# A change to a kernel

A Trainium2 kernel in raw Bass. Each change is traced through the code before it is run; then its result is given, and at the end why.

## The inputs

From the reference program:

~~~python
D_MODEL = 1024
BATCH = 1
SEQ = 1024
DEPTH = 1
DEC_BATCH = 8
DEC_SEQ = 8
PAST_LEN = 4096
PAGE_SIZE = 128
N_META = 16
MLA_HEADS = 8
MLA_Q_RANK = 256
MLA_KV_RANK = 128
MLA_NOPE = 64
MLA_ROPE = 32
MLA_V = 64
MLA_WIDTH = MLA_HEADS * MLA_V
MLA_SCALE = (MLA_NOPE + MLA_ROPE) ** -0.5
ROPE_THETA = 10000.0
Q_BLOCK = 128
HG_HEADS = 4
HG_DK = 128
HG_DV = 128
HG_WIDTH = HG_HEADS * HG_DV
HG_CHUNK = 64
N_EXPERTS = 64
TOP_K = 8
D_EXPERT = 256
D_SHARED = 256
ROUTED_SCALE = 2.5
MOE_BLOCK = 128
NORM_EPS = 1e-6
ALPHA = (2.0 * DEPTH) ** 0.25
BETA = (8.0 * DEPTH) ** -0.25
IN_SPLITS = (MLA_Q_RANK, MLA_KV_RANK, MLA_ROPE, HG_HEADS * HG_DK, HG_HEADS * HG_DK,
             HG_WIDTH, HG_WIDTH, D_MODEL, D_MODEL)
D_IN = MLA_Q_RANK + MLA_KV_RANK + MLA_ROPE + 2 * HG_HEADS * HG_DK + 2 * HG_WIDTH + 2 * D_MODEL
kernel_name = 'hybrid_mla_hgrn2_moe_step'
~~~

The reference program's inputs, by name, type and shape:

~~~text
x_prompt: float32 [1, 1024, 1024]
x_sample: float32 [8, 8, 1024]
cache_mla_ckv: float32 [1, 320, 128, 128]
cache_mla_krope: float32 [1, 320, 128, 32]
state_hgrn: float32 [1, 8, 4, 128, 128]
page_table: int32 [8, 32]
meta_tokens: float32 [16, 1024]
hg_lb_logits: float32 [2, 512]
w_in: float32 [1, 1024, 4512]
q_norm: float32 [1, 256]
kv_norm: float32 [1, 128]
w_uq: float32 [1, 256, 768]
w_uk: float32 [1, 128, 8, 64]
w_uv: float32 [1, 128, 8, 64]
hg_norm: float32 [1, 128]
w_br_mla: float32 [1, 512, 1024]
w_br_hg: float32 [1, 512, 1024]
w_out: float32 [1, 1024, 1024]
ln1_g: float32 [1, 1024]
ln1_b: float32 [1, 1024]
router_w: float32 [1, 1024, 64]
router_bias: float32 [1, 64]
w_exp_gate: float32 [1, 64, 1024, 256]
w_exp_up: float32 [1, 64, 1024, 256]
w_exp_down: float32 [1, 64, 256, 1024]
w_sh_gate: float32 [1, 1024, 256]
w_sh_up: float32 [1, 1024, 256]
w_sh_down: float32 [1, 256, 1024]
ln2_g: float32 [1, 1024]
ln2_b: float32 [1, 1024]
~~~

## The kernel

This version passes the check below. Parts that the changes do not touch are left out, as marked.

~~~python
import concourse.bass as bass
from concourse import mybir
from contextlib import ExitStack
import numpy as np
F32 = mybir.dt.float32
F32R = mybir.dt.float32r
BF16 = mybir.dt.bfloat16
I32 = mybir.dt.int32
ALU = mybir.AluOpType
ACT = mybir.ActivationFunctionType
AX = mybir.AxisListType
DM, SEQ, N_META, SAMPLES, NEW, PAST, PAGE = 1024, 1024, 16, 8, 8, 4096, 128
HEADS, NOPE, ROPE, VDIM, QRANK, CKV = 8, 64, 32, 64, 256, 128
HGH, HGD = 4, 128
# ... lines 15 to 20 left out
TP = N_META + SEQ
TS = SAMPLES * NEW
T = TP + TS
NT = -(-T // 128)
LAST = T - 128 * (NT - 1)
TAIL = TP - 128 * (NT - 1)
# ... lines 27 to 29 left out
C_Q, C_KV, C_KR = 0, QRANK, QRANK + CKV
C_HQ = C_KR + ROPE
C_HF = C_HQ + HGH * HGD
# ... lines 33 to 44 left out
def rows(i):
    return 128 if i < NT - 1 else LAST
class Arena:
    def __init__(self, tensor, words):
        self.tensor, self.words, self.at = tensor, words, 0
    def take(self, *shape):
        n = int(np.prod(shape))
        v = self.tensor[:, self.at:self.at + n]
        self.at += n
        assert self.at <= self.words, (self.at, self.words)
        if len(shape) == 2:
            v = v.rearrange("p (a b) -> p a b", a=shape[0])
        if len(shape) == 3:
            v = v.rearrange("p (a b c) -> p a b c", a=shape[0], b=shape[1])
        if len(shape) == 4:
            v = v.rearrange("p (a b c d) -> p a b c d", a=shape[0], b=shape[1], c=shape[2])
        return v
class Steps:
    def __init__(self, eng, sem):
        self.eng, self.sem, self.n = eng, sem, 0
# ... lines 65 to 73 left out
def stage_latents(nc, S, I, O):
    arena, split, PS = S.arena, S.split, S.psum
# ... lines 76 to 95 left out
    sem = S.sem
# ... lines 97 to 99 left out
    full, act_free, dve_free = sem("l_full"), sem("l_actf"), sem("l_dvef")
# ... lines 101 to 103 left out
    row_banks = [(S.ckv_rows, CKV, 0, 4, 128), (S.ckv_rows, CKV, 4, 4, 128), (S.ckv_rows, CKV, 8, 1, LAST),
                 (S.kr_rows, ROPE, 0, 8, 128), (S.kr_rows, ROPE, 8, 1, LAST)]
# ... lines 106 to 161 left out
    def _(pe):
        def split_product(t, n, g, out):
# ... lines 164 to 170 left out
            ins.then_inc(full, 1)
        def product(out, pairs):
            for j, (w, v) in enumerate(pairs):
                ins = pe.matmul(out, w, v, start=(j == 0), stop=(j == len(pairs) - 1))
            ins.then_inc(full, 1)
        for t, (kind, n, a) in enumerate(order):
# ... lines 177 to 190 left out
            elif kind == "uk":
# ... lines 192 to 195 left out
                ins.then_inc(full, 1)
# ... lines 197 to 200 left out
            elif kind == "rows":
                pe.wait_ge(c_ready, 9)
                pe.wait_ge(kr_ready, NCH)
                dst, w, first, m, p = row_banks[a]
                src = S.ckvT if w == CKV else S.krT[0:ROPE]
                for i in range(first, first + m):
                    ins = pe.transpose(bank(t)[0:p, w * (i - first):w * (i - first + 1)], src[:, 128 * i:128 * i + p], S.ident[0:w, 0:w])
                ins.then_inc(full, 1)
            elif kind == "lat":
                await_free(pe, place["qn", NCH - 1, 2 * a + 1])
                await_free(pe, place["uk", 0, a])
                for h in range(4 * a, 4 * a + 4):
                    ins = pe.matmul(bank(t)[:, LAST * (h % 4):LAST * (h % 4 + 1)], ukT[0:NOPE, h], S.qh[0:NOPE, h, T - LAST:T],
                                    start=True, stop=True)
                ins.then_inc(full, 1)
    @block.scalar
    def _(act):
        def round_x(q):
            act.wait_ge(raw_in[q % RING], 16 * (q // RING + 1))
            if q == 8:
                act.wait_ge(full, place["kr", 0, 0] + 1)
# ... lines 222 to 230 left out
        for t, (kind, n, a) in enumerate(order):
# ... lines 232 to 237 left out
            act.wait_ge(full, t + 1)
# ... lines 239 to 255 left out
            elif kind == "lat":
                act.copy(S.qlat[:, 4 * a:4 * a + 4].rearrange("p h t -> p (h t)"), out[:, 0:4 * LAST]).then_inc(act_free, 1)
            elif kind == "rows":
                dst, w, first, m, p = row_banks[a]
                act.copy(dst[0:p, first:first + m], bank(t)[0:p, 0:w * m].rearrange("p (i c) -> p i c", c=w)).then_inc(act_free, 1)
    @block.vector
    def _(dve):
# ... lines 263 to 277 left out
        for t, (kind, n, a) in enumerate(order):
# ... lines 279 to 281 left out
            dve.wait_ge(full, t + 1)
# ... lines 283 to 311 left out
def stage_prompt_attention(nc, S, I, O):
    arena, PS, sem = S.arena, S.psum, S.sem
# ... lines 314 to 330 left out
    K = NOPE + ROPE
    at, last_in, waits_for, turn = [], [None] * 4, [], 0
# ... lines 333 to 344 left out
    unit(("k", 0, 0), "A")
# ... lines 346 to 348 left out
    for step in range(2, U + 4):
        if step >= 5 and step % 2:
            unit(("f", (step - 5) // 2), "A")
# ... lines 352 to 354 left out
        for c in parts(w):
            unit(("p", w, c), "A" if c == 0 else "DA"[w % 2])
        if w % 16 == 8 and w + 8 < U:
            unit(("k", w // 16 + 1, 0), "A")
# ... lines 359 to 361 left out
    def await_copy(eng, name):
        done = sum(1 for other, n in number.items() if n <= number[name] and engine_of[other] == engine_of[name])
        eng.wait_ge(copied_act if engine_of[name] == "A" else copied_dve, done)
# ... lines 365 to 373 left out
    def _(sp):
# ... lines 375 to 377 left out
        full = 128 * (NT - 1)
        for dst, dsts, src in ((O[2], O[5], S.ckv_rows), (O[3], O[6], S.kr_rows)):
            sp.dma_start(v(dst)[0:full].rearrange("(i p) c -> p i c", p=128), src[:, 0:NT - 1]).then_inc(kv_out, 16)
            sp.dma_start(v(dst)[full:TP], src[0:TAIL, NT - 1]).then_inc(kv_out, 16)
            sp.dma_start(w(dsts), src[TAIL:LAST, NT - 1]).then_inc(kv_out, 16)
        sp.wait_ge(kv_out, 6 * 16)
    @block.gpsimd
    def _(pool):
        for h in range(2, HEADS):
            pool.wait_ge(kr_ready, h)
            pool.tensor_copy(kh[NOPE:K, h], S.krT[0:ROPE, 0:128 * QT]).then_inc(kr_ready, 1)
        pool.wait_ge(kr_ready, HEADS)
        own = Steps(pool, picked)
        def pick(w):
            if w < 8:
                p, e = w // 2, w % 2
                c = TAIL + NEW * w
                own.link(pool.tensor_copy(S.qs_c[:, p, 64 * e:64 * (e + 1)].rearrange("p (h t) -> p h t", h=HEADS), S.qlat[:, :, c:c + NEW]))
            elif w == 8:
                own.link(pool.tensor_copy(S.qt_c.rearrange("p (h t) -> p h t", h=HEADS), S.qlat[:, :, 0:TAIL]))
            elif w < 17:
                h = w - 9
                own.link(pool.tensor_copy(S.qt_r[0:ROPE, TAIL * h:TAIL * (h + 1)], S.qh[NOPE:K, h, T - LAST:T - LAST + TAIL]))
            elif w < 49:
                h, p = (w - 17) // 4, (w - 17) % 4
                c = T - LAST + TAIL + 2 * NEW * p
                dst = S.qs_r[0:ROPE, p].rearrange("p (e h t) -> p e h t", e=2, h=HEADS)[:, :, h]
                own.link(pool.tensor_copy(dst, S.qh[NOPE:K, h, c:c + 2 * NEW].rearrange("p (e t) -> p e t", e=2)))
# ... lines 406 to 413 left out
    def _(pe):
# ... lines 415 to 423 left out
        def scores(w):
# ... lines 425 to 435 left out
            for c in parts(w):
                n = min(512, span(w) - 512 * c)
                diag = i // 4 == c
                ins = pe.matmul(PS[:, at[w] + c, 0:n], S.qh[0:K, h, 128 * i:128 * (i + 1)], kh[0:K, h, 512 * c:512 * c + n],
# ... lines 440 to 452 left out
        def values(m):
# ... lines 454 to 462 left out
            for j in range(i + 1):
                for e in range(2):
                    h = 2 * p + e
                    ins = pe.matmul(PS[VDIM * e:VDIM * (e + 1), 6, 0:128], vr[:, j, VDIM * h:VDIM * (h + 1)],
                                    pT[:, (2 * m + e) % 4, 128 * j:128 * (j + 1)], start=(j == 0), stop=(j == i), skip_group_check=True)
# ... lines 468 to 508 left out
    def _(act):
        act.copy(kh[NOPE:K, 0], S.krT[0:ROPE, 0:128 * QT]).then_inc(kr_ready, 1)
        act.copy(kh[NOPE:K, 1], S.krT[0:ROPE, 0:128 * QT]).then_inc(kr_ready, 1)
        take_keys(act, act.copy, 0, 0)
        for step in range(U + 4):
# ... lines 514 to 526 left out
            if 2 <= step < U + 2:
                w = step - 2
                for c in parts(w):
                    if engine_of[("p", w, c)] == "A":
# ... lines 531 to 567 left out
    arena.at = mark
def stage_sample_attention(nc, S, I, O):
    arena, PS, sem = S.arena, S.psum, S.sem
    mark = arena.at
    GROUPS = PAST // 512
    PAIRS, HB = SAMPLES // 2, GROUPS // 2
    STEPS = 2 * PAIRS
    REST = LAST
# ... lines 576 to 580 left out
    pR = probs[:, 1, 0:PAIRS * REST].rearrange("p (n c) -> p n c", n=PAIRS)
    qr4 = arena.take(PAIRS, 128)
    oX = arena.take(HEADS, LAST)
    oP, oR, oC = arena.take(2, 128), arena.take(PAIRS, 128), arena.take(2, 128)
    smask_b, tmask_b = krT[:, 0, 0:PAIRS * REST // 2].bitcast(BF16), krT[:, 1, 0:TAIL // 2].bitcast(BF16)
    NM, LS, W = arena.take(PAIRS, 3), arena.take(PAIRS, 3), arena.take(PAIRS, 3)
    nM, Lsum = arena.take(PAIRS), arena.take(PAIRS)
# ... lines 588 to 590 left out
    smask, tmask = kT.rearrange("p a b -> p (a b)")[:, 0:PAIRS * REST], kT.rearrange("p a b -> p (a b)")[:, 512:512 + TAIL]
# ... lines 592 to 601 left out
    for j in range(3):
        unit(("tail", j), "AD"[j % 2])
# ... lines 604 to 621 left out
    def await_copy(eng, name):
        done = sum(1 for other, n in number.items() if n <= number[name] and engine_of[other] == engine_of[name])
        eng.wait_ge(copied_act if engine_of[name] == "A" else copied_dve, done)
# ... lines 625 to 627 left out
    def take_unit(eng, copy, name, dst, src):
        eng.wait_ge(turned, number[name] + 1)
        copy(dst, src).then_inc(copied_act if engine_of[name] == "A" else copied_dve, 1)
# ... lines 631 to 640 left out
    def _(sp):
# ... lines 642 to 645 left out
        for a in range(2):
            for hf in range(2):
                sp.wait_ge(past_in[a][hf], 64 * (PAIRS // 2))
        S.inputs_in = [S.keep(f"h_r{q}") for q in range(3)]
# ... lines 650 to 652 left out
    def _(pool):
# ... lines 654 to 671 left out
        for n in range(2, PAIRS):
# ... lines 673 to 675 left out
    def _(pe):
# ... lines 677 to 694 left out
        def scores(k):
# ... lines 696 to 700 left out
            for e in range(2):
                for y in range(HB):
                    pe.matmul(PS[64 * e:64 * (e + 1), y], qr4[ROPE * y:ROPE * (y + 1), n, 64 * e:64 * (e + 1)],
                              krT[ROPE * y:ROPE * (y + 1), e], start=True, stop=False, skip_group_check=True)
            for y in range(HB):
                for e in range(2):
                    await_copy(pe, ("kc", k, y, e))
                for e in range(2):
                    ins = pe.matmul(PS[64 * e:64 * (e + 1), y], S.qs_c[:, n, 64 * e:64 * (e + 1)], kT[:, 2 * y + e],
                                    start=False, stop=True, skip_group_check=True)
# ... lines 711 to 719 left out
        def values(k):
# ... lines 721 to 725 left out
            for y in range(HB):
                await_copy(pe, ("p", k, y))
                for r in range(4):
                    for e in range(2):
                        ins = pe.matmul(PS[64 * e:64 * (e + 1), 7, 0:CKV], pT[:, y, 128 * r + 64 * e:128 * r + 64 * (e + 1)],
                                        past_c[:, s, e * GROUPS + HB * hf + y, CKV * r:CKV * (r + 1)],
                                        start=(y == 0 and r == 0), stop=(y == HB - 1 and r == 3), skip_group_check=True)
            ins.then_inc(pv_done, 1)
        def turn_out(n):
            name = ("o", n)
            pe.wait_ge(pair_ready, n + 1)
            await_bank(pe, name)
            pe.transpose(PS[:, bank(name), 0:128], oC[:, n % 2], S.ident).then_inc(turned, 1)
        pe.wait_ge(bf_ready, 2)
        for g in range(3):
            n = 512 if g < 2 else TAIL
            pe.matmul(PS[:, g, 0:n], S.qt_c, S.ckvT[:, 512 * g:512 * g + n], start=True, stop=False)
        for n in range(PAIRS):
            pe.matmul(PS[:, 3, REST * n:REST * (n + 1)], S.qs_c[:, n], S.ckvT[:, T - REST:T], start=(n == 0), stop=False, skip_group_check=True)
        for g in range(3):
            n = 512 if g < 2 else TAIL
            pe.matmul(PS[:, g, 0:n], S.qt_r[0:ROPE], S.krT[0:ROPE, 512 * g:512 * g + n], start=False, stop=g < 2)
        for n in range(PAIRS):
            pe.matmul(PS[:, 3, REST * n:REST * (n + 1)], S.qs_r[0:ROPE, n], S.krT[0:ROPE, T - REST:T], start=False, stop=False, skip_group_check=True)
        pe.matmul(PS[:, 2, 0:TAIL], S.ident_b, tmask_b, start=False, stop=True).then_inc(tail_full, 1)
        pe.matmul(PS[:, 3, 0:PAIRS * REST], S.ident_b, smask_b, start=False, stop=True, skip_group_check=True).then_inc(rest_full, 1)
        pe.wait_ge(tail_exp, 1)
        for j in range(3):
            name = ("tail", j)
            for r in range(4 if j < 2 else 1):
                m = 128 if j < 2 else TAIL
                ins = pe.transpose(PS[0:m, bank(name), 128 * r:128 * (r + 1)], probs[:, 0, 512 * j + 128 * r:512 * j + 128 * r + m], S.ident)
            ins.then_inc(turned, 1)
        pe.wait_ge(rest_exp, PAIRS)
        await_bank(pe, ("rest",))
        for n in range(PAIRS):
            ins = pe.transpose(PS[0:REST, bank(("rest",)), 128 * n:128 * (n + 1)], pR[:, n], S.ident)
        ins.then_inc(turned, 1)
        for j in range(3):
            await_copy(pe, ("tail", j))
            for r in range(4 if j < 2 else 1):
                m = 128 if j < 2 else TAIL
# ... lines 768 to 770 left out
        for n in range(PAIRS):
            ins = pe.matmul(PS[:, 3, CKV * n:CKV * (n + 1)], pT[0:REST, 3, 128 * n:128 * (n + 1)], S.ckv_rows[0:REST, NT - 1],
                            start=(n == 0), stop=(n == PAIRS - 1), skip_group_check=True)
# ... lines 774 to 780 left out
        for k in range(STEPS + 1):
# ... lines 782 to 789 left out
            if k in (4, 6):
                turn_out((k - 4) // 2)
        turn_out(2)
        turn_out(3)
        await_copy(pe, ("o", 3))
        for h in range(HEADS):
            ins = pe.matmul(PS[VDIM * (h % 2):VDIM * (h % 2 + 1), 0, LAST * (h // 2):LAST * (h // 2 + 1)],
# ... lines 797 to 799 left out
    def _(act):
        act.wait_ge(tail_maxed, 1)
        act.activation(probs[:, 0, 0:1024 + TAIL], PS[:, 0:3].rearrange("p b c -> p (b c)")[:, 0:1024 + TAIL], ACT.Exp, bias=tail_nm,
                       accum_out=tail_sum).then_inc(tail_exp, 1)
        act.wait_ge(rest_maxed, 1)
        for n in range(PAIRS):
            act.activation(pR[:, n], PS[:, 3, REST * n:REST * (n + 1)], ACT.Exp, bias=NM[:, n, 2:3], accum_out=LS[:, n, 2:3]).then_inc(rest_exp, 1)
        for j in (0, 2):
            m, w = (128, 512) if j < 2 else (TAIL, 128)
            take_unit(act, act.copy, ("tail", j), pT[0:m, j, 0:w], PS[0:m, bank(("tail", j)), 0:w])
# ... lines 810 to 846 left out
    def _(dve):
# ... lines 848 to 854 left out
        dve.tensor_reduce(tail_nm, PS[:, 0:3].rearrange("p b c -> p (b c)")[:, 0:1024 + TAIL], AX.X, ALU.max, negate=True).then_inc(tail_maxed, 1)
        dve.wait_ge(rest_full, 1)
        dve.tensor_reduce(NM[:, :, 2], PS[:, 3, 0:PAIRS * REST].rearrange("p (n c) -> p n c", n=PAIRS), AX.X, ALU.max, negate=True).then_inc(rest_maxed, 1)
        dve.wait_ge(tail_exp, 1)
        own.did(dve.reciprocal(tail_sum, tail_sum))
        take_unit(dve, dve.tensor_copy, ("tail", 1), pT[:, 1], PS[:, bank(("tail", 1))])
# ... lines 861 to 864 left out
        take_unit(dve, dve.tensor_copy, ("tail_o",), oX[:, :, 0:TAIL], PS[:, bank(("tail_o",)), 0:128].rearrange("p (h t) -> p h t", h=HEADS))
# ... lines 866 to 877 left out
        def join(n):
            dve.wait_ge(exp_done, HB * (2 * n + 2))
            dve.wait_ge(rest_exp, PAIRS)
# ... lines 881 to 893 left out
        def take_out(n):
            name = ("o", n)
            dve.wait_ge(turned, number[name] + 1)
            for e in range(2):
                c = TAIL + 2 * NEW * n + NEW * e
# ... lines 899 to 919 left out
        dve.tensor_copy(S.mlaT[:, :, 128 * (NT - 1):T], PS[:, 0, 0:4 * LAST].rearrange("p (a t) -> p a t", a=4)).then_inc(m_done, 1)
    S.close(block)
    arena.at = mark
def stage_recurrence_inputs(nc, S, I, O):
    arena, split, PS, sem = S.arena, S.split, S.psum, S.sem
    HI, LO = 0, 1
    PRODUCTS = ((HI, HI), (HI, LO), (LO, HI))
    GROUPS = 2 * HGH
# ... lines 928 to 968 left out
    def _(pe):
        for g in range(2):
            for i in range(NT):
                u = NT * g + i
                if u >= 4:
                    first = u - 4
                    pe.wait_ge(row_free[first // NT], first % NT + 1)
# ... lines 976 to 1085 left out
def stage_recurrence(nc, S, I, O):
    arena, PS, sem = S.arena, S.psum, S.sem
    mark = arena.at
    LV, LC = 7, 5
    FULL = NT - 1
    PAIRS = FULL // 2
    NB = 1 + SAMPLES
    samp, state = arena.take(SAMPLES, HGH, HGD), arena.take(HGH, HGD)
# ... lines 1094 to 1100 stand in the diff
    hg = arena.take(2, HGH * 128)
    ms = arena.take(2, HGH)
    carrier = arena.take(18)
    mask_words = arena.take(LC * HGH * 32 // 4).bitcast(I32)
    masks = mask_words.bitcast(mybir.dt.uint8).rearrange("p (l h t) -> p l h t", l=LC, h=HGH)
    QZ = arena.take(HGH, NB, LAST)
    KZ = arena.take(3, HGH * 128)
    bmask = arena.take(NB)
# ... lines 1109 to 1116 stand in the diff
    partial = sem("r_part")
    kr_full, kr_copied, o_full, u_full, s_ready = sem("r_krf"), sem("r_krc"), sem("r_of"), sem("r_uf"), sem("r_sr")
    squared, ms_ready, rooted, rinv_ready, hg_ready, t_full, t_copied = (sem("r_" + x) for x in ("sq", "ms", "rt", "ri", "hg", "tf", "tc"))
    kz_ready, state_out = sem("r_kz"), S.keep("r_out")
    S.state_out, S.merge_in = state_out, [S.keep(f"m_r{j}") for j in range(3)]
    def h3(v, n=128):
        return v.rearrange("p (h t) -> p h t", h=HGH)[:, :, 0:n]
    def c3(v):
        return v.rearrange("p (h t) -> p h t", h=HGH)
# ... lines 1126 to 1129 left out
    def _(sp):
        sp.dma_start(mask_words, I["c_levels"]).then_inc(consts, 16)
        sp.dma_start(eye.rearrange("p h t -> p (h t)"), I["c_eye4"]).then_inc(consts, 16)
        sp.dma_start(bmask[0:LAST], I["c_blocks"]).then_inc(consts, 16)
# ... lines 1134 to 1136 left out
        sp.wait_ge(s_ready, FULL + NB)
# ... lines 1138 to 1140 left out
    def _(pool):
        pool.memset(state.rearrange("p h v -> p (h v)"), 0.0).then_inc(zeroed, 1)
        pool.memset(A.rearrange("p b h t -> p (b h t)"), 0.0).then_inc(zeroed, 1)
        pool.memset(AL.rearrange("p h t -> p (h t)"), 0.0).then_inc(zeroed, 1)
        pool.memset(QZ.rearrange("p h b t -> p (h b t)"), 0.0).then_inc(zeroed, 1)
        def grow_keys(c, l):
# ... lines 1147 to 1155 stand in the diff
            pool.tensor_tensor(kk[:, :, 0], kk[:, :, 0], tt[:, :, 1:2].to_broadcast([128, m, half]), ALU.mult).then_inc(k_grown[b], 1)
        for p in range(PAIRS):
            for l in range(1, LV + 1):
# ... lines 1159 to 1190 stand in the diff
                for h in range(HGH):
                    for g in (0, 64):
                        at = 128 * h + g
                        ins = pe.matmul(PS[g:g + 32, 7, 128 * b + 32 * h:128 * b + 32 * (h + 1)], K[:, s, at:at + 32], Q[:, s, at + 32:at + 64],
# ... lines 1195 to 1210 stand in the diff
                ins = pe.transpose(PS[0:n, 4, 128 * h:128 * (h + 1)], K[:, c % 4, 128 * h:128 * h + n], S.ident)
            ins.then_inc(kr_full, 1)
        def outputs(c):
            b = c % 2
            pe.wait_ge(seven_out, c + 1)
            if c:
# ... lines 1217 to 1221 left out
            for h in range(HGH):
                cols = slice(128 * h, 128 * (h + 1))
                pe.matmul(PS[:, 2 + b, cols], A[:, b, h], S.hrows[:, c, cols], start=True, stop=False)
                ins = pe.matmul(PS[:, 2 + b, cols], Q[:, c % 4, cols], state[:, h], start=False, stop=True)
            ins.then_inc(o_full, 1)
            pe.wait_ge(kr_copied, c + 1)
            for h in range(HGH):
                cols = slice(128 * h, 128 * (h + 1))
                ins = pe.matmul(PS[:, 5, cols], KR[:, b, cols], S.hrows[:, c, cols], start=True, stop=True)
            ins.then_inc(u_full, 1)
        def turn_out(c, n=128):
            pe.wait_ge(hg_ready, c + 1)
            if c:
                pe.wait_ge(t_copied, c)
# ... lines 1236 to 1269 stand in the diff
        pe.wait_ge(s_ready, c)
        pe.wait_ge(hg_ready, c - 1)
        pe.wait_ge(qz_ready, NB)
        pe.wait_ge(samp_in, 16)
        for h in range(HGH):
            cols = slice(128 * h, 128 * (h + 1))
            pe.matmul(PS[0:n, 2, cols], AL[0:n, h], S.hrows[0:n, FULL, cols], start=True, stop=False)
# ... lines 1277 to 1279 left out
        for b in range(NB):
            pe.wait_ge(kz_ready, b + 1)
            if b >= 2:
                pe.wait_ge(s_ready, FULL + b - 1)
            for h in range(HGH):
                cols = slice(128 * h, 128 * (h + 1))
                ins = pe.matmul(PS[:, (5, 7)[b % 2], cols], KZ[0:n, b % 3, cols], S.hrows[0:n, FULL, cols], start=True, stop=True)
            ins.then_inc(u_full, 1)
        turn_out(FULL, n)
    @block.scalar
    def _(act):
        def bring(c, n=128):
# ... lines 1292 to 1298 stand in the diff
            act.copy(h3(Q[:, c % 4], n), S.hq[:, :, cols])
            act.copy(h3(TL[0][:, b], n), S.hf[:, :, cols])
            act.activation(h3(K[:, c % 4], n), S.hf[:, :, cols], ACT.Copy, bias=1.0, scale=-1.0).then_inc(in_ready, 1)
        def keep_k(c, n=128):
            act.wait_ge(kr_full, c + 1)
            if c >= 2:
                act.wait_ge(u_full, c - 1)
            act.copy(KR[0:n, c % 2], PS[0:n, 4]).then_inc(kr_copied, 1)
        def squares(c, n=128):
            b = c % 2
            act.wait_ge(o_full, c + 1)
            for h in range(HGH):
                ins = act.activation(hg[0:n, b, 128 * h:128 * (h + 1)], PS[0:n, 2 + b, 128 * h:128 * (h + 1)], ACT.Square, accum_out=ms[0:n, b, h:h + 1])
            ins.then_inc(squared, 1)
        def root(c, n=128):
            act.wait_ge(ms_ready, c + 1)
            act.activation(ms[0:n, c % 2], ms[0:n, c % 2], ACT.Sqrt).then_inc(rooted, 1)
        def keep_out(c, n=128):
            act.wait_ge(t_full, c + 1)
            act.copy(S.hq[:, :, 128 * c:128 * c + n], h3(PS[:, 6], n)).then_inc(t_copied, 1)
        bring(0)
        bring(1)
        for p in range(PAIRS):
            c = 2 * p
# ... lines 1323 to 1335 stand in the diff
            for b in range(2):
                act.wait_ge(taken[b], 6 * p + 6)
# ... lines 1338 to 1355 stand in the diff
        for x in (c - 2, c - 1):
            squares(x)
            root(x)
        keep_out(c - 2)
        act.wait_ge(taken[0], 6 * PAIRS + 5)
        for g, m in groups(n):
            ins = act.copy(AL[g:g + m, :, g:g + m], c3(C[g:g + m, 0])[:, :, 0:m])
        ins.then_inc(a_ready, 1)
        keep_k(c, n)
        keep_out(c - 1)
        squares(c, n)
        root(c, n)
        keep_out(c, n)
# ... lines 1369 to 1378 stand in the diff
                r, w = only or n, only or 32
                dve.copy_predicated(a[0:r, :, 0:w], masks[0:r, l - 1, :, 0:w], p[0:r, :, 0:w]).then_inc(taken[b], 1)
# ... lines 1381 to 1389 stand in the diff
            dve.tensor_tensor(TL[l][:, b] if l < LV else total[:, c % 4], tt[:, :, 0], tt[:, :, 1], ALU.mult)
            dve.tensor_tensor(qq[:, :, 1], qq[:, :, 1], tt[:, :, 0:1].to_broadcast([128, m, half]), ALU.mult).then_inc(q_grown[b], 1)
        def grow_last(l):
# ... lines 1393 to 1399 stand in the diff
            m = n // (2 * half)
            for h in range(HGH):
                tt = t[:, h].rearrange("p (m two) -> p m two", two=2)
                qq = q[:, h].rearrange("p (m two x) -> p m two x", two=2, x=half)
                kk = k[:, h].rearrange("p (m two x) -> p m two x", two=2, x=half)
                dst = TL[l][:, 0].rearrange("p (h m) -> p h m", h=HGH)[:, h, 0:m]
                dve.tensor_tensor(dst, tt[:, :, 0], tt[:, :, 1], ALU.mult)
                dve.tensor_tensor(qq[:, :, 1], qq[:, :, 1], tt[:, :, 0:1].to_broadcast([128, m, half]), ALU.mult)
                ins = dve.tensor_tensor(kk[:, :, 0], kk[:, :, 0], tt[:, :, 1:2].to_broadcast([128, m, half]), ALU.mult)
            ins.then_inc(q_grown[0], 1)
# ... lines 1410 to 1414 left out
        def mean(c, n=128):
            dve.wait_ge(squared, c + 1)
            dve.tensor_scalar(ms[0:n, c % 2], ms[0:n, c % 2], 1.0 / HGD, EPS, ALU.mult, ALU.add).then_inc(ms_ready, 1)
        def finish(c, n=128):
            b = c % 2
            dve.wait_ge(rooted, c + 1)
            dve.reciprocal(ms[0:n, b], ms[0:n, b]).then_inc(rinv_ready, 1)
            dve.wait_ge(rinv_ready, c + 1)
            for h in range(HGH):
                ins = dve.scalar_tensor_tensor(hg[0:n, b, 128 * h:128 * (h + 1)], PS[0:n, 2 + b, 128 * h:128 * (h + 1)],
                                               ms[0:n, b, h:h + 1], S.hrows[0:n, c, 512 + 128 * h:512 + 128 * (h + 1)], ALU.mult, ALU.mult)
            ins.then_inc(hg_ready, 1)
        def advance(c):
# ... lines 1428 to 1474 stand in the diff
        def keys(b):
            if b >= 3:
                dve.wait_ge(u_full, FULL + b - 2)
            dve.tensor_scalar(KZ[0:n, b % 3], KR[0:n, 0], bmask[0:n, b:b + 1], None, ALU.mult).then_inc(kz_ready, 1)
        for b in range(3):
            keys(b)
        dve.wait_ge(o_full, FULL + 1)
        for b in range(NB):
            st = state if b == 0 else samp[:, b - 1]
            tot = (lambda h: total[:, 0, h:h + 1]) if b == 0 else (lambda h, b=b: t8[:, h, b + 1:b + 2])
            new_state(st, (5, 7)[b % 2], tot, FULL + b + 1)
            if b + 3 < NB:
                keys(b + 3)
        mean(FULL, n)
        finish(FULL, n)
    S.close(block)
    arena.at = mark
def stage_merge(nc, S, I, O):
    arena, split, PS, sem = S.arena, S.split, S.psum, S.sem
# ... lines 1494 to 1506 left out
    S.wout_in = sem("m_wout")
# ... lines 1508 to 1685 left out
def stage_route(nc, S, I, O):
    arena, PS, sem = S.arena, S.psum, S.sem
# ... lines 1688 to 1703 left out
    before, before_b = arena.take(128), arena.take(64).bitcast(BF16)
# ... lines 1705 to 1717 left out
    wd_in, full, gate_free = sem("d_wd"), sem("d_full"), sem("d_free")
# ... lines 1719 to 1760 left out
    def _(pool):
# ... lines 1762 to 1769 left out
        pool.wait_ge(full, 4)
# ... lines 1771 to 1785 left out
    def _(pe):
# ... lines 1787 to 1821 left out
        def shared(g, n):
# ... lines 1823 to 1826 left out
            if n == NCH - 1:
                ins.then_inc(full, 1)
# ... lines 1829 to 1883 left out
    def _(act):
# ... lines 1885 to 1897 left out
        for f in range(2):
            act.wait_ge(full, 2 * f + 1)
# ... lines 1900 to 1903 left out
    def _(dve):
# ... lines 1905 to 1957 left out
        def shared_hidden(f):
            dve.wait_ge(gate_free, f + 1)
            dve.wait_ge(full, 2 * f + 2)
# ... lines 1961 to 2005 left out
    arena.at = mark
# ... lines 2007 to 2016 left out
        at = T2 + 4 * DM
# ... lines 2018 to 2020 left out
        at = FREE + 5 * DM
# ... lines 2022 to 2031 left out
def stage_experts(nc, S, I, O):
    split, PS, sem, X = S.split, S.psum, S.sem, S.X
# ... lines 2034 to 2094 left out
    def _(pool):
# ... lines 2096 to 2114 left out
        def scatter(s, turn, at, first=False):
            n = 2 * turn + s
            if s or not first:
# ... lines 2118 to 2126 left out
        def body(it, gathers, ends, first=False):
            at = [layer(2 * it + j) for j in range(2 + (2 if not ends else 0) + (gathers == 2))]
            for s in range(2):
# ... lines 2130 to 2138 left out
                scatter(s, it, at[s], first)
# ... lines 2140 to 2145 left out
        body(0, 2, False, first=True)
# ... lines 2147 to 2152 left out
    def _(pe):
        last = last_pair(pe)
        def turn(s, turn_, r, first=False, before=None):
# ... lines 2156 to 2158 left out
            if not first:
# ... lines 2160 to 2171 left out
        def gate_up(s, turn_, first=False):
            n = 2 * turn_ + s
            pe.wait_ge(xrest_copied, n + 1)
            for j in (GATE, UP):
                if first:
# ... lines 2177 to 2179 left out
            for k in range(KD):
                for w in (GATE, UP):
                    for f in range(2):
                        q, at = REST * (2 * w + f), DEXP * k + 128 * f
                        ins = pe.matmul(PS[q:q + REST, RBANK, 0:128], x_rest[:, k], raw[s][w][:, at:at + 128],
                                        start=(k == 0), stop=(k == KD - 1), skip_group_check=True)
# ... lines 2186 to 2188 left out
            if first:
# ... lines 2190 to 2214 left out
        def down_rest(s, turn_, following):
# ... lines 2216 to 2219 left out
            for f in range(2):
                for q in range(4):
                    at = DM * f + 256 * q
                    ins = pe.matmul(PS[REST * q:REST * (q + 1), EBANK, 0:256], hT_rest[:, f], raw[s][DOWN][:, at:at + 256],
                                    start=(f == 0), stop=(f == 1), skip_group_check=True)
# ... lines 2225 to 2239 left out
        def first_turns(s):
            turn(s, 0, 0, first=(s == 0))
            turn_rest(s, 0)
            turn(s, 0, 1, first=(s == 0))
        first_turns(0)
        gate_up(0, 0, first=True)
# ... lines 2246 to 2380 left out
def stage_out(nc, S, I, O):
    arena, PS, sem = S.arena, S.psum, S.sem
# ... lines 2383 to 2391 left out
    def _(sp):
        for i in range(NT):
            sp.dma_start(y[0:rows(i), i], S.y_dram[128 * i:128 * i + rows(i)]).then_inc(y_in[i], 16)
        for i in range(NT):
# ... lines 2396 to 2403 left out
            else:
                sp.dma_start(O[0][0, SEQ - TAIL:SEQ], y[0:TAIL, i]).then_inc(out, 16)
                sp.dma_start(O[1].rearrange("s n d -> (s n) d"), y[TAIL:LAST, i]).then_inc(out, 16)
        sp.wait_ge(out, 16 * (NT + 1))
    @block.scalar
    def _(act):
        def root(i):
            act.wait_ge(var_ready, i + 1)
            act.activation(mv[0:rows(i), i, 1:2], mv[0:rows(i), i, 1:2], ACT.Sqrt).then_inc(rooted, 1)
        act.dma_start(gb[:, 0], I["ln2_g"]).then_inc(gb_in, 16)
        act.dma_start(gb[:, 1], I["ln2_b"]).then_inc(gb_in, 16)
        root(0)
        for i in range(NT):
            r = rows(i)
            if i + 1 < NT:
                root(i + 1)
# ... lines 2420 to 2459 left out
    arena.at = mark
class State:
    def __init__(self, nc, ctx):
        self.nc, self.ctx = nc, ctx
        self.base = Arena(ctx.enter_context(nc.sbuf_tensor("base", [128, BASE], F32)), BASE)
        self.psum = ctx.enter_context(nc.psum_tensor("banks", [128, 8, 512], F32))
# ... lines 2466 to 2468 left out
    def sem(self, name):
        self.sems.append(self.nc.alloc_semaphore(name))
        return self.sems[-1]
# ... lines 2472 to 2477 left out
        arena = Arena(part.enter_context(self.nc.sbuf_tensor(name, [128, words], kind)), words)
# ... lines 2479 to 2494 left out
BASE = 128 + 64 + 4 * EXPERTS + 8
# ... lines 2496 to 2498 left out
def build(nc, I, O):
    with ExitStack() as ctx:
        S = State(nc, ctx)
        S.ident = S.base.take(128)
        S.ident_b = S.base.take(64).bitcast(BF16)
        S.blocks_i = S.base.take(2, 2 * EXPERTS).bitcast(I32)
        S.pairs_i = S.base.take(2).bitcast(I32)
        mla = S.space("mla", 4 * T).tensor
        S.mlaT = mla[:, :].rearrange("p (a t) -> p a t", a=4)
        S.early = mla[:, :]
        S.raw = S.space("raw", RAW).tensor[:, :]
        a = S.space("keys", HEADS * VDIM + 2 * T + NT * CKV + 10 * 128)
        S.wuv = a.take(HEADS * VDIM)
        S.ckvT, S.krT = a.take(T), a.take(T)
        S.ckv_rows = a.take(NT, CKV)
        S.qs_c, S.qs_r = a.take(4, 128), a.take(4, 128)
        S.qt_c, S.qt_r = a.take(128), a.take(128)
        a = S.space("queries", HEADS * (T + LAST + NOPE) + NT * ROPE)
        S.qh = a.take(HEADS, T)
        S.qlat = a.take(HEADS, LAST)
        S.wuk = a.take(HEADS * NOPE)
        S.kr_rows = a.take(NT, ROPE)
        S.split = S.space("latents_split", 4 * KD * CH + 6 * KD * 128 + 4 * KD * ROPE, F32R)
        S.arena = S.space("latents_rest")
        stage_latents(nc, S, I, O)
        S.shut(4)
        S.arena = S.space("prompt")
        stage_prompt_attention(nc, S, I, O)
        S.shut(3)
        S.arena = S.space("sample")
# ... lines 2529 to 2532 left out
        S.hq = hq[:, :].rearrange("p (h t) -> p h t", h=HGH)
        hg = S.space("hg", HGH * T + NT * 1024 + 512)
        S.hf = hg.take(HGH, T)
        S.hrows = hg.take(NT, 1024)
        S.gain_b = hg.take(512)
        S.split = S.space("inputs_split", 2 * KD * T + 8 * KD * 128, F32R)
        S.arena = S.space("inputs_rest")
        stage_recurrence_inputs(nc, S, I, O)
        S.shut(4)
        S.arena = S.space("recurrence")
        stage_recurrence(nc, S, I, O)
        S.shut(3)
        S.table = nc.dram_tensor("slot_table", [SLOTS, 2], I32).ap()
        S.x1_dram = nc.dram_tensor("x1_rows", [T, DM], F32).ap()
        S.y_dram = nc.dram_tensor("y_rows", [T, DM], F32).ap()
        mix = S.space("mix", KD * T + KD * DM)
        S.merged = mix.take(KD, T)
        S.wout = mix.take(KD, DM)
        S.split = S.space("merge_split", 2 * KD * CH + 16 * CH + 6 * (KD + 4) * 128, F32R)
        S.arena = S.space("merge_rest")
# ... lines 2553 to 2555 left out
        S.xT = a.take(KD, T)
        S.x1 = a.take(NT, DM)
        S.x_pair, S.gain_bias = (mla[:, 2 * DM * j:2 * DM * (j + 1)].rearrange("p (a n) -> p a n", a=2) for j in range(2))
        S.w_shared = hq[:, 0:2 * KD * DEXP].rearrange("p (j k n) -> p j k n", j=2, k=KD)
        S.X = ExpertBuffers(S, mla, hq, mix.tensor)
# ... lines 2561 to 2563 left out
        S.split = S.space("split", SPLIT, F32R)
        stage_experts(nc, S, I, O)
        S.shut(0)
        S.arena = S.space("out")
        stage_out(nc, S, I, O)
def constants():
# ... lines 2570 to 2577 left out
    smask = np.full((128, 4, LAST), NEG, np.float32)
    for p in range(4):
        for r in range(128):
            c = TAIL + NEW * (2 * p + e[r])
            smask[r, p, c:c + t[r] + 1] = 0.0
    tmask = np.where(np.arange(TAIL)[None] <= (k % TAIL)[:, None], 0.0, NEG).astype(np.float32)
# ... lines 2584 to 2587 left out
    rowblock = np.where(np.arange(LAST) < TAIL, 0, 1 + (np.arange(LAST) - TAIL) // NEW)
# ... lines 2589 to 2605 left out
def kernel(**inputs):
# ... lines 2607 to 2609 left out
    arrays, I = {}, {}
# ... lines 2611 to 2627 left out
    first = [C_Q, C_Q + 128, C_KV] + [c + 128 * h for h in range(HGH) for c in (C_HQ, C_HF)]
    inputs["w_cols"] = np.stack([flat(slabs(w[:, c:c + 128])) for c in first])
# ... lines 2630 to 2647 left out
        I[name] = nc.dram_tensor(f"in_{name}", a.shape, mybir.dt.from_np(a.dtype), kind="ExternalInput").ap()
# ... lines 2649 to 2652 left out
~~~

## The check

Each version is built for the chip and then run in the instruction-level simulator with its race detector on. The run must end, and the outputs must be finite and agree with the reference within bounds. A version can fail by a data race, a semaphore race, a deadlock, NaN or inf, wrong values, a read of memory that it has not written, or a refusal by the build. The simulator fills memory that was never written with NaN and refuses most reads of bytes that still belong to an earlier tile.

## Change 1, to the kernel above

~~~diff
--- before.py
+++ after.py
@@ -1094,7 +1094,7 @@
     Q, K = arena.take(4, HGH * 128), arena.take(4, HGH * 128)
     TL = [arena.take(2, HGH * (128 >> l)) for l in range(LV)]
     total = arena.take(4, HGH)
-    C = arena.take(2, HGH * 32)
+    C = arena.take(4, HGH * 32)
     A = arena.take(2, HGH, 128)
     AL = arena.take(HGH, LAST)
     KR = arena.take(2, HGH * 128)
@@ -1109,8 +1109,10 @@
     eye = arena.take(HGH, 32)
     consts, samp_in, zeroed, qz_ready = sem("r_consts"), sem("r_samp"), sem("r_s0"), sem("r_qz")
     in_ready = sem("r_in")
+    zero_full = [sem("r_zf0"), sem("r_zf1")]
     lv_full = [sem("r_lf0"), sem("r_lf1")]
     taken = [sem("r_lu0"), sem("r_lu1")]
+    begun = [sem("r_b0"), sem("r_b1")]
     q_grown = [sem("r_g0"), sem("r_g1")]
     k_grown = [sem("r_k0"), sem("r_k1")]
     six_out, seven_out, a_ready = sem("r_six"), sem("r_sev"), sem("r_a")
@@ -1147,9 +1149,11 @@
             p, b = c // 2, c % 2
             half = 1 << (l - 1)
             m = HGH * (128 >> l)
-            pool.wait_ge(lv_full[b], 8 * p + l + 1)
-            pool.wait_ge(q_grown[b], 8 * p + l)
-            if l >= 2:
+            pool.wait_ge(lv_full[b], 7 * p + l)
+            if l == 1:
+                pool.wait_ge(begun[b], p + 1)
+            else:
+                pool.wait_ge(q_grown[b], 7 * p + l - 1)
                 pool.wait_ge(k_grown[b], 7 * p + l - 1)
             tt = TL[l - 1][:, b].rearrange("p (m two) -> p m two", two=2)
             kk = K[:, c % 4].rearrange("p (m two x) -> p m two x", two=2, x=half)
@@ -1159,32 +1163,34 @@
                 for b in range(2):
                     grow_keys(2 * p + b, l)
         pool.wait_ge(zeroed, 4)
-        pool.wait_ge(q_grown[0], 8 * PAIRS + 5)
+        pool.wait_ge(q_grown[0], 7 * PAIRS + 4)
         for b in range(NB):
             c0, n = (0, TAIL) if b == 0 else (TAIL + NEW * (b - 1), NEW)
             pool.tensor_copy(QZ[:, :, b, c0:c0 + n], h3(Q[:, 0])[:, :, c0:c0 + n]).then_inc(qz_ready, 1)
     @block.tensor
     def _(pe):
-        def near(c, n=128):
+        def near(c, n, full):
             for h in range(HGH):
                 for g, m in groups(n):
                     at = 128 * h + g
                     ins = pe.matmul(PS[g:g + m, c % 2, 32 * h:32 * h + m], K[:, c % 4, at:at + m], Q[:, c % 4, at:at + m], start=True, stop=True)
-            ins.then_inc(lv_full[c % 2], 1)
+            ins.then_inc(full, 1)
+        def first(c, n=128):
+            p, b = c // 2, c % 2
+            pe.wait_ge(in_ready, c + 1)
+            if p:
+                pe.wait_ge(taken[b], 6 * p)
+            near(c, n, zero_full[b])
         def level(c, l):
             p, b, s = c // 2, c % 2, c % 4
-            if l == 0:
-                pe.wait_ge(in_ready, c + 1)
-                if p:
-                    pe.wait_ge(seven_out, 2 * (p - 1) + b + 1)
+            if l == 1:
+                pe.wait_ge(begun[b], p + 1)
             else:
-                pe.wait_ge(q_grown[b], 8 * p + l)
-                if l > 1:
-                    pe.wait_ge(k_grown[b], 7 * p + l - 1)
-                if l < 6:
-                    pe.wait_ge(taken[b], 6 * p + l)
+                pe.wait_ge(q_grown[b], 7 * p + l - 1)
+                pe.wait_ge(k_grown[b], 7 * p + l - 1)
             if l < 6:
-                near(c)
+                pe.wait_ge(taken[b], 6 * p + l)
+                near(c, 128, lv_full[b])
             elif l == 6:
                 if p:
                     pe.wait_ge(six_out, 2 * p)
@@ -1195,16 +1201,19 @@
                                         start=True, stop=True, skip_group_check=True)
                 ins.then_inc(lv_full[b], 1)
             else:
-                pe.wait_ge(taken[b], 6 * p + 6)
+                if p:
+                    pe.wait_ge(kr_copied, 2 * p)
                 for h in range(HGH):
                     at = 128 * h
-                    ins = pe.matmul(PS[0:64, b, 64 * h:64 * (h + 1)], K[:, s, at:at + 64], Q[:, s, at + 64:at + 128], start=True, stop=True)
+                    ins = pe.matmul(PS[64 * b:64 * (b + 1), 4, 64 * h:64 * (h + 1)], K[:, s, at:at + 64], Q[:, s, at + 64:at + 128],
+                                    start=True, stop=True, skip_group_check=True)
                 ins.then_inc(lv_full[b], 1)
         def turn_k(c, n=128):
             p, b = c // 2, c % 2
-            pe.wait_ge(q_grown[b], 8 * p + (8 if c < FULL else 5))
+            pe.wait_ge(q_grown[b], 7 * p + (7 if c < FULL else 4))
             if c < FULL:
                 pe.wait_ge(k_grown[b], 7 * p + 7)
+            pe.wait_ge(seven_out, min(2 * p + 2, FULL))
             if c:
                 pe.wait_ge(kr_copied, c)
             for h in range(HGH):
@@ -1236,34 +1245,41 @@
             for h in range(HGH):
                 ins = pe.transpose(PS[:, 6, 128 * h:128 * h + n], hg[0:n, c % 2, 128 * h:128 * (h + 1)], S.ident[0:n, 0:n])
             ins.then_inc(t_full, 1)
-        def tail(c, l):
-            if l == 0:
+        def tail(c, l, second=4):
+            if l == 1:
                 turn_k(c)
                 turn_k(c + 1)
-            if l == 1:
+            if l == 2:
                 outputs(c)
-            if l == 3:
+            if l == second:
                 outputs(c + 1)
-            if l == 4:
+            if l == second + 1:
                 turn_out(c)
+            if l == 7:
+                turn_out(c + 1)
+        first(0)
+        first(1)
         for p in range(PAIRS):
-            for l in range(LV + 1):
+            for l in range(1, LV + 1):
+                if l == LV:
+                    if p + 1 < PAIRS:
+                        first(2 * p + 2)
+                        first(2 * p + 3)
+                    else:
+                        first(FULL, LAST)
                 for b in range(2):
                     level(2 * p + b, l)
                 if p:
                     tail(2 * (p - 1), l)
-                    if l == 6:
-                        turn_out(2 * p - 1)
-        n, c, base = LAST, FULL, 8 * PAIRS
-        for l in range(5):
-            if l == 0:
-                pe.wait_ge(in_ready, c + 1)
-                pe.wait_ge(seven_out, 2 * PAIRS - 1)
+        n, c = LAST, FULL
+        for l in range(1, 5):
+            pe.wait_ge(taken[0], 6 * PAIRS + l)
+            if l == 1:
+                pe.wait_ge(begun[0], PAIRS + 1)
             else:
-                pe.wait_ge(taken[0], 6 * PAIRS + l)
-                pe.wait_ge(q_grown[0], base + l)
-            near(c, n)
-            tail(c - 2, l)
+                pe.wait_ge(q_grown[0], 7 * PAIRS + l - 1)
+            near(c, n, lv_full[0])
+            tail(c - 2, l, 3)
         turn_out(c - 1)
         turn_k(c, n)
         pe.wait_ge(a_ready, 1)
@@ -1292,7 +1308,7 @@
             p, b = c // 2, c % 2
             cols = slice(128 * c, 128 * c + n)
             if p:
-                act.wait_ge(q_grown[b], 8 * (p - 1) + 2)
+                act.wait_ge(q_grown[b], 7 * (p - 1) + 1)
                 act.wait_ge(k_grown[b], 7 * (p - 1) + 1)
             if p >= 2:
                 act.wait_ge(u_full, c - 3)
@@ -1323,13 +1339,15 @@
             if p:
                 keep_k(c - 2)
                 keep_k(c - 1)
-                for x in (c - 2, c - 1):
-                    squares(x)
-                    root(x)
+                squares(c - 2)
+                root(c - 2)
             bring(c + 2, 128 if c + 2 < FULL else LAST)
+            if p:
+                squares(c - 1)
             if c + 3 < FULL:
                 bring(c + 3)
             if p:
+                root(c - 1)
                 keep_out(c - 2)
             if p == 0:
                 act.wait_ge(zeroed, 4)
@@ -1338,18 +1356,18 @@
                 if p:
                     act.wait_ge(o_full, c - 1 + b)
                 for g, m in groups(128):
-                    act.copy(A[g:g + m, b, :, g:g + m], c3(C[g:g + m, b]))
+                    act.copy(A[g:g + m, b, :, g:g + m], c3(C[g:g + m, (c + b) % 4]))
             for b in range(2):
-                act.wait_ge(lv_full[b], 8 * p + 7)
+                act.wait_ge(lv_full[b], 7 * p + 6)
             for b in range(2):
                 for g in (0, 64):
                     ins = act.copy(A[g:g + 32, b, :, g + 32:g + 64], c3(PS[g:g + 32, 7, 128 * b:128 * (b + 1)]))
                 ins.then_inc(six_out, 1)
+            for b in range(2):
+                act.wait_ge(lv_full[b], 7 * p + 7)
+                act.copy(A[0:64, b, :, 64:128], PS[64 * b:64 * (b + 1), 4, 0:256].rearrange("p (h t) -> p h t", h=HGH)).then_inc(seven_out, 1)
             if p:
                 keep_out(c - 1)
-            for b in range(2):
-                act.wait_ge(lv_full[b], 8 * p + 8)
-                act.copy(A[0:64, b, :, 64:128], PS[0:64, b, 0:256].rearrange("p (h t) -> p h t", h=HGH)).then_inc(seven_out, 1)
         n, c = LAST, FULL
         keep_k(c - 2)
         keep_k(c - 1)
@@ -1369,10 +1387,16 @@
     @block.vector
     def _(dve):
         own = Steps(dve, partial)
-        def take_level(b, l, full, n=128, only=None):
-            dve.wait_ge(lv_full[b], full)
+        def take_level(c, l, n=128, only=None):
+            b = c % 2
+            if l == 0:
+                dve.wait_ge(zero_full[b], c // 2 + 1)
+                if c >= 4:
+                    dve.wait_ge(seven_out, c - 3)
+            else:
+                dve.wait_ge(lv_full[b], 7 * (c // 2) + l)
             dve.memset(carrier[:, 2 * l + b:2 * l + b + 1], 0.0)
-            a, p = c3(C[0:n, b]), c3(PS[0:n, b, 0:HGH * 32])
+            a, p = c3(C[0:n, c % 4]), c3(PS[0:n, b, 0:HGH * 32])
             if l == 0:
                 dve.tensor_tensor(a, p, eye[0:n], ALU.mult).then_inc(taken[b], 1)
             else:
@@ -1381,9 +1405,12 @@
         def grow(c, l):
             p, b = c // 2, c % 2
             if l == 0:
-                dve.tensor_tensor(Q[:, c % 4], Q[:, c % 4], TL[0][:, b], ALU.mult).then_inc(q_grown[b], 1)
+                dve.tensor_tensor(Q[:, c % 4], Q[:, c % 4], TL[0][:, b], ALU.mult).then_inc(begun[b], 1)
                 return
-            dve.wait_ge(q_grown[b], 8 * p + l)
+            if l == 1:
+                dve.wait_ge(begun[b], p + 1)
+            else:
+                dve.wait_ge(q_grown[b], 7 * p + l - 1)
             half, m = 1 << (l - 1), HGH * (128 >> l)
             tt = TL[l - 1][:, b].rearrange("p (m two) -> p m two", two=2)
             qq = Q[:, c % 4].rearrange("p (m two x) -> p m two x", two=2, x=half)
@@ -1393,7 +1420,7 @@
             n = LAST
             q, k = h3(Q[:, 0], n), h3(K[:, 0], n)
             if l == 0:
-                dve.tensor_tensor(q, q, h3(TL[0][:, 0], n), ALU.mult).then_inc(q_grown[0], 1)
+                dve.tensor_tensor(q, q, h3(TL[0][:, 0], n), ALU.mult).then_inc(begun[0], 1)
                 return
             half = 1 << (l - 1)
             t = TL[l - 1][:, 0].rearrange("p (h m) -> p h m", h=HGH)[:, :, 0:n // half]
@@ -1428,47 +1455,62 @@
             dve.wait_ge(o_full, c + 1)
             new_state(state, 5, lambda h: total[:, c % 4, h:h + 1], c + 1)
         def tail(c, l):
-            if l == 1:
+            if l == 2:
                 advance(c)
-            if l == 2:
+            if l == 3:
                 mean(c)
-            if l == 3:
+            if l == 4:
                 finish(c)
                 advance(c + 1)
-            if l == 4:
+            if l == 5:
                 mean(c + 1)
+            if l == 6:
+                finish(c + 1)
         dve.wait_ge(consts, 48)
         dve.wait_ge(zeroed, 4)
+        for b in range(2):
+            take_level(b, 0)
+            grow(b, 0)
         for p in range(PAIRS):
-            for l in range(LV + 1):
+            for l in range(1, LV + 1):
+                if l == LV:
+                    if p + 1 < PAIRS:
+                        for b in range(2):
+                            take_level(2 * p + 2 + b, 0)
+                            grow(2 * p + 2 + b, 0)
+                    else:
+                        take_level(FULL, 0, LAST)
+                        grow_last(0)
                 for b in range(2):
                     if l < 6:
-                        if l == 0 and p:
-                            dve.wait_ge(seven_out, 2 * (p - 1) + b + 1)
-                        take_level(b, l, 8 * p + l + 1)
+                        take_level(2 * p + b, l)
                     else:
-                        dve.wait_ge(lv_full[b], 8 * p + l + 1)
+                        dve.wait_ge(lv_full[b], 7 * p + l)
                     grow(2 * p + b, l)
                 if p:
                     tail(2 * p - 2, l)
-                    if l == 5:
-                        finish(2 * p - 1)
-        n, c, base = LAST, FULL, 8 * PAIRS
-        dve.wait_ge(seven_out, FULL - 1)
-        for l in range(4):
-            take_level(0, l, base + l + 1, n)
-            if l:
-                dve.wait_ge(q_grown[0], base + l)
+        n, c = LAST, FULL
+        for l in range(1, 4):
+            take_level(c, l, n)
+            if l == 1:
+                dve.wait_ge(begun[0], PAIRS + 1)
+            else:
+                dve.wait_ge(q_grown[0], 7 * PAIRS + l - 1)
             grow_last(l)
-            tail(c - 2, l)
-        take_level(0, 4, base + 5, n, only=TAIL)
-        dve.wait_ge(q_grown[0], base + 4)
+            if l == 2:
+                advance(c - 2)
+                mean(c - 2)
+            if l == 3:
+                finish(c - 2)
+                advance(c - 1)
+                mean(c - 1)
+        take_level(c, 4, n, only=TAIL)
+        dve.wait_ge(q_grown[0], 7 * PAIRS + 3)
         t8 = TL[3][:, 0].rearrange("p (h m) -> p h m", h=HGH)
         q, k = h3(Q[:, 0]), h3(K[:, 0])
         own.did(dve.tensor_tensor(total[:, 0:1].rearrange("p a h -> p h a"), t8[:, :, 0:1], t8[:, :, 1:2], ALU.mult))
         dve.tensor_tensor(q[:, :, NEW:TAIL], q[:, :, NEW:TAIL], t8[:, :, 0:1].to_broadcast([128, HGH, NEW]), ALU.mult)
         dve.tensor_tensor(k[:, :, 0:NEW], k[:, :, 0:NEW], t8[:, :, 1:2].to_broadcast([128, HGH, NEW]), ALU.mult).then_inc(q_grown[0], 1)
-        tail(c - 2, 4)
         finish(c - 1)
         dve.wait_ge(kr_copied, FULL + 1)
         own.settle()
~~~

### Trace

1. Hunks in order.
   - `C` grows from 2 to 4 slots (+256 words). `zero_full[2]` and `begun[2]` are added.
   - `grow_keys`: waits on `lv_full` and `q_grown` are renumbered to 7 per pair, and a `begun` wait is added for l = 1. Pool's final wait becomes `7 * PAIRS + 4`.
   - PE: `near` takes a semaphore. `first(c)` does level 0 into bank `c % 2`. Level 7 moves from bank `b` to bank 4, partitions 64b..64b+63. `turn_k` gains a `seven_out` wait. The tail schedule moves by one level, and level 0 of the next pair precedes level 7.
   - ACT: `bring` waits renumbered, squares/root reordered, `C[(c + b) % 4]`, seventh-level copy from bank 4 moved before `keep_out(c - 1)`.
   - DVE: `take_level(c, l)` with `C[c % 4]`, `grow` with `begun`, level 0 early, tail and last-chunk code moved.

2. Constants: T = 1104, NT = 9, LAST = 80, TAIL = 16, FULL = 8, PAIRS = 4. Space: the visible takes of this stage are about 19,400 words, and the resident mla, raw, hq, hg and base are about 26,500. That is about 184 KB per partition; the growth is 1 KB. No pressure is visible.

3. Counters per pair and parity. `lv_full` rises once for l = 1..7, so 7p+l. `q_grown` and `k_grown` also rise 7 times. `taken` rises for l = 0..5, six times. `begun` and `zero_full` rise once. For chunk 8: `begun[0]` reaches 5 = PAIRS + 1; `lv_full[0]` reaches 32; `taken[0]` reaches 29, as ACT's `6 * PAIRS + 5` asks; `q_grown[0]` gets l = 1, 2, 3 and the final k product, 28 + 4 = 32, matching Pool's wait and `turn_k`'s `7 * 4 + 4`. Each counter has one incrementing engine, so no wait can be met by a rival increment.

4. Can `first(c)` overwrite bank b while DVE still reads it? `pe.wait_ge(taken[b], 6 * p)` is the level-5 take of pair p-1; level 7 has left that bank. For chunk 8 it is 24, the last take of chunk 6. Level 1 then waits `taken[b] >= 6p + 1`, the level-0 take. The removed `seven_out` waits on banks 0 and 1 have no reader left to protect.

5. Slots of `C`. Chunk 4 takes slot 0 during pair 1, with `seven_out >= 1`; chunk 8 takes it in pair 3 with `seven_out >= 5`. ACT's copy of slot 0 precedes the corresponding seven copy on its FIFO queue, so that count covers the read. At p = 3 ACT reads slots 2 and 3, and the final `AL` copy reads slot 0 = 8 % 4. The extra `taken` increment for the next pair only exceeds `6p + 6`, and writes another slot.

6. Bank 4 is now shared by key transposes and level 7. Before level 7, `kr_copied >= 2p` means both transposes of pair p-1 were copied. Before the transposes, `seven_out >= min(2p + 2, FULL)` means both level-7 blocks of their pair were copied; for chunk 8 this is 8. Within a pair, ACT may read partitions 0-63 after `lv_full[0]` while PE writes 64-127. Is that a bank conflict? The Trainium skill's PSUM page says different 32-partition quadrants of one bank run clean, and these are quadrants 0-1 against 2-3. The b = 1 output starts at partition 64 with 64 columns, a legal column tile. Each matmul there starts and stops its own columns, so a cleared bit loses no data. ACT's input is 64 partitions of PSUM and its output is fp32 SBUF.

7. `Q`, `K`, `TL[0]`. Level 0 reads unscaled Q; DVE scales only after `zero_full`, then raises `begun`. Pool's l = 1 waits `lv_full 7p+1` and `begun p+1`. `bring(c)` overwrites `TL[0][:, b]` after `q_grown` and `k_grown` at `7(p-1)+1`, covering level 0's scale and both l = 1 readers. `bring(8)` refills slot 0 after `keep_k(4)` and `u_full >= 5`; `bring(c + 3)` likewise follows `keep_k(c - 1)` and `u_full >= c`. Could DVE overwrite `TL[1]` for the next pair while Pool still reads it? DVE waits for `lv_full` of level 1, which PE issues after level 7 of the previous pair waited for `k_grown` 7(p-1)+6. Closed; higher levels have later waits. `total[c % 4]` is rewritten only after the older `advance`.

8. Deadlock in a middle pair, p = 1 (c = 2). ACT `keep_k(0)` and `keep_k(1)` need PE tail l = 1, whose `seven_out >= 2` came in ACT's previous iteration. `squares(0)` needs outputs at l = 2; `root(0)` needs DVE `mean(0)` at l = 3. `bring(4)` needs `u_full >= 1`, and `squares(1)` needs outputs(1) at l = 4, fed by DVE `advance(0)` at l = 2. `bring(5)` follows outputs(1); `root(1)` needs DVE `mean(1)` at l = 5, and `finish(1)` sits at l = 6. PE's `turn_out(0)` at l = 5 needs `finish(0)` at DVE l = 4. At l = 7 PE needs `in_ready` 5 and 6, both already brought. DVE's level-0 takes need `seven_out` 1 and 2, from pair 0. ACT's `keep_out(1)` comes after the seven copies, whose level-7 products precede `turn_out(1)` on PE. No cycle is visible.

9. First trip: `bring(0)`, `bring(1)`, then `first(0)`, `first(1)`; DVE's initial takes have no C or bank predecessor. `bring(2)` waits `q_grown` 1 from level 1, which needs only pair 0 data.

10. Last chunk. PE waits `taken[0]` 25..28 and `begun` 5 or `q_grown` 29..31; DVE produces each one level earlier. `outputs(6)` is at l = 2 and `outputs(7)` at l = 3 (`second=3`), after DVE's `advance(6)` at l = 2. DVE at l = 3 runs `finish(6)`, `advance(7)`, `mean(7)`; ACT supplies root(6) after `mean(6)`, then `squares(7)`. `turn_out(6)` at l = 4 and `turn_out(7)` after it find `finish(6)` and `finish(7)`; the latter needs `root(7)`, already served by `mean(7)`. `turn_k(8)` finds `kr_copied` 8.

11. Reuse of `hg` and `ms`: `squares(c)` follows `outputs(c)`, while `turn_out(c - 2)` stands earlier on PE at l = 5 or 7 of the previous pair. `turn_out` itself waits for `finish`, so both buffers are free. In the end phase, `turn_out(6)` precedes chunk 8's output products. Every old wait on `8 * p` in the printed lines has been changed; no `base` remains there. The waits on left-out lines of `outputs` and `new_state` cannot be inspected.

12. No fault follows from the printed lines. The riskiest new access is the level-7 use of bank 4, closed by `kr_copied >= 2p`, by `turn_k`'s `seven_out` wait and by the separate quadrants of the two parities. The forecast is a pass, with residual doubt over that concurrent quadrant access and the unprinted waits.

Verdict before the run: it passes the check (chance of passing: 85 in 100).

### Result

The version passed the check.

## Why change 1 passed

A near version failed with a data race:

~~~text
PsumBankConflict: PSUM bank conflict (core 0): PE WRITE(banks) and the earlier Activation READ(banks) both use PSUM bank 7, partitions 0-31, and nothing orders them: the earlier instruction is Activation instruction #436 and engine PE is only synchronized with Activation instructions through #425.
Prior Instruction I-8288 : ACT TensorCopy out=[dt.float32@recurrence_set+11808:[[26696, 32], [128, 4], [1, 32]]] in=[dt.float32@banks_set+3712:[[4096, 32], [1, 128]]] 
[cut]
~~~

From that version to this one:

~~~diff
--- before.py
+++ after.py
@@ -1203,8 +1203,8 @@
             else:
                 if p:
-                    pe.wait_ge(seven_out, 2 * (p - 1) + b + 1)
+                    pe.wait_ge(kr_copied, 2 * p)
                 for h in range(HGH):
                     at = 128 * h
-                    ins = pe.matmul(PS[64 * b:64 * (b + 1), 7, 256 + 64 * h:256 + 64 * (h + 1)], K[:, s, at:at + 64], Q[:, s, at + 64:at + 128],
+                    ins = pe.matmul(PS[64 * b:64 * (b + 1), 4, 64 * h:64 * (h + 1)], K[:, s, at:at + 64], Q[:, s, at + 64:at + 128],
                                     start=True, stop=True, skip_group_check=True)
                 ins.then_inc(lv_full[b], 1)
@@ -1214,4 +1214,5 @@
             if c < FULL:
                 pe.wait_ge(k_grown[b], 7 * p + 7)
+            pe.wait_ge(seven_out, min(2 * p + 2, FULL))
             if c:
                 pe.wait_ge(kr_copied, c)
@@ -1365,5 +1366,5 @@
             for b in range(2):
                 act.wait_ge(lv_full[b], 7 * p + 7)
-                act.copy(A[0:64, b, :, 64:128], PS[64 * b:64 * (b + 1), 7, 256:512].rearrange("p (h t) -> p h t", h=HGH)).then_inc(seven_out, 1)
+                act.copy(A[0:64, b, :, 64:128], PS[64 * b:64 * (b + 1), 4, 0:256].rearrange("p (h t) -> p h t", h=HGH)).then_inc(seven_out, 1)
             if p:
                 keep_out(c - 1)
~~~

The deciding rule is the Trainium skill's PSUM page: two engines must not use one bank and 32-partition quadrant at the same time, even at disjoint columns. The message applies the same rule.

The weakest place is the new home of level 7. In the near version it wrote bank 7, columns 256 to 511. ACT's level-6 copies read `c3(PS[g:g + 32, 7, 128 * b:128 * (b + 1)])`. The message's source offset 3712 is 7 * 512 + 128, so the read is that copy for b = 1, g = 0. The PE write is likely level 7 with b = 0 of the same pair. Its wait, `seven_out` at `2 * (p - 1) + b + 1`, stands under `if p:`, so it is absent in the first pair and otherwise reaches only the previous pair's copies.

This version writes bank 4, where the other user is the key transpose. `pe.wait_ge(kr_copied, 2 * p)` puts every earlier `keep_k` read before level 7. `pe.wait_ge(seven_out, min(2 * p + 2, FULL))` puts both seventh-level reads before the next transposes. Between parities, ACT may read partitions 0-63 while PE writes 64-127, which are different quadrants. In bank 7, level 6 still waits for `six_out` at `2 * p`, and level 7 no longer touches it in the pair loop.

The trace in hindsight. The forecast was right. Step 6 decided it: it names both bank 4 waits and tests the parities by quadrant, the rule the near version broke in bank 7. The counts hold on recount: 7 level increments per pair, `taken[0]` at 29, `q_grown[0]` at 32, and `seven_out` 5 for chunk 8. Steps 2 and 11 lean partly on left-out lines. Step 12's quadrant doubt is closed by the skill page's measurement for the chip; the pass shows only that the checker reported nothing. The trace never examined bank 7, whose level-6 reads caused the near failure.

To carry over. When a matmul output moves to another PSUM bank, list every other engine's access to that bank and quadrant, whatever the columns, and find the wait that covers each in both directions.
